# One layer of latent attention, state-space mixing and a squared-ReLU MLP

A Trainium2 kernel in raw Bass, and a series of changes to it. Each change is traced through the code, then its result is given.

The kernel runs one layer over 576 tokens: 512 prefill tokens and eight sequences of eight tokens that read a paged cache. The sync engine streams weight blocks into the two slots of `wraw`; the scalar engine copies each block's high part to `whi`, the GpSimd engine subtracts to get `wlo`, and the tensor engine adds three products per block into `acc[g % 2]`, which the vector engine empties. Between the input and output blocks come the state-space part, eight attention heads over the prefill tokens, and a loop over the eight sequences that fetches 16 pages each. The MLP runs in four quarters, with `ru`, `us`, `uH` and `uL` passed between the vector, scalar, GpSimd and tensor engines. Buffers sit at fixed offsets and share bytes across phases, and ordering between engines comes from counted semaphores.

## The inputs

The reference program's inputs, by name, type and shape:

~~~text
x_prompt: float32 [1, 512, 1024]
x_sample: float32 [8, 8, 1024]
cache_kv_latent: float32 [1, 160, 128, 256]
cache_k_rope: float32 [1, 160, 128, 32]
state_ssm: float32 [1, 8, 8, 64, 128]
state_conv: float32 [1, 8, 3, 1024]
page_table: int32 [8, 16]
norm_attn: float32 [1, 1024]
w_in: float32 [1, 1024, 2216]
q_norm: float32 [1, 384]
kv_norm: float32 [1, 256]
w_uq: float32 [1, 384, 768]
w_uk: float32 [1, 8, 64, 256]
w_uv: float32 [1, 8, 256, 64]
conv_w: float32 [1, 4, 1024]
conv_b: float32 [1, 1024]
dt_bias: float32 [1, 8]
a_log: float32 [1, 8]
d_skip: float32 [1, 8]
ssm_norm: float32 [1, 512]
w_out: float32 [1, 1024, 1024]
norm_mlp: float32 [1, 1024]
w_up: float32 [1, 1024, 4096]
w_down: float32 [1, 4096, 1024]
norm_final: float32 [1024]
~~~

## The kernel

This version passes the check below. Parts that the changes do not touch are left out, as marked.

~~~python
import concourse.bass as bass
from concourse import mybir
from contextlib import ExitStack
P = 128
D = 1024
KT = D // P
TP, NB, TS = 512, 8, 8
SA = NB * TS
T = TP + SA
HALF = T // 2
QL, CL, RP = 384, 256, 32
H, DH = 8, 64
NST = 128
PAST, PAGE = 2048, 128
NPG = PAST // PAGE
POOL = 160
QT_N = TP // P
CONV_K = 4
EPS = 1e-6
SCALE = float(64 + RP) ** -0.5
NEG = -1e30
B_Q, B_KV, B_SP, B_X, B_Z, N_IN = 0, 3, 5, 6, 14, 18
B_OUT = N_IN
B_MLP = B_OUT + 8
N_BLK = B_MLP + 64
QUARTERS = 4
V_GATT, V_GQ, V_GKV, V_CW, V_CB, V_GS, V_GM, V_GF, V_D, V_DTB, V_AL, V_EPS, V_BM, V_QM = (
    0, 8, 11, 13, 45, 53, 57, 65, 73, 77, 78, 79, 80, 88)
NV = 92
C_ID, C_ONE, C_ROT, C_AM, C_TRI, C_NEG, C_SNEG, C_COS, C_SIN, C_SM, C_RST, C_REP, C_RREP = (
    0, 128, 256, 384, 512, 640, 768, 832, 1408, 1984, 2496, 3072, 3584)
NC_ = 3712
PADW = 3 + TP + NB * (3 + TS)
CW = PADW - 3
SB0 = 3 + TP
GOFF = [0, 512, 896, 1152, 1280]
def build(nc, wst, x_d, kv_d, kr_d, h0_d, sc_d, wuq_d, wukT_d, wuk_d, wuv_d, vec_d, con_d, pt_d,
          y_o, c_o, kr_o, sp_o, ss_o, cn_o):
    f32, f32r, i32 = mybir.dt.float32, mybir.dt.float32r, mybir.dt.int32
    ALU, ACT, AX = mybir.AluOpType, mybir.ActivationFunctionType, mybir.AxisListType
    ctx = ExitStack()
    with ctx:
        base = (nc.sbuf_base + 31) // 32 * 32
        room = nc.sbuf_usable_end - base
        def at(name, shape, off, dt=f32):
            size = 4
            for s in shape[1:]:
                size *= s
            assert off + size <= room, (name, off + size, room)
            return nc.alloc_sbuf_tensor_at(name, shape, dt, offset=base + off)
        made = {}
        def sem(name):
            if name not in made:
                made[name] = ctx.enter_context(nc.semaphore(name))
            return made[name]
# ... lines 56 to 105 left out
        QT = at("QT", [96, H, TP], r)
        KTt = at("KTt", [96, H, TP], r + 16384)
        V = at("V", [P, QT_N, 512], r + 32768)
# ... lines 109 to 115 left out
        qabs = at("qabs", [P, 2, 512], o)
        qps = at("qps", [P, 512], o + 4096)
        snew = at("snew", [64, 512], o + 46336)
        c64 = at("c64", [64, 256], o + 50944)
        ckv = [at("ckv0", [P, NPG, CL], 0), at("ckv1", [P, NPG, CL], r)]
        ckr = [at("ckr0", [P, NPG, RP], 16384), at("ckr1", [P, NPG, RP], r + 16384)]
        CTr = at("CTr", [P, 2, PAST], r + 18432)
        KRr = at("KRr", [P, 4, P], r + 34816)
        sS = at("sS", [P, 1088], r + 36864)
        pS = at("pS", [P, 1088], r + 41216)
        mxs = at("mxs", [P, P], r + 48160)
        rm = at("rm", [SA, 1], r + 45824)
        dgm = at("dgm", [SA, SA], r + 45856)
        psm = at("psm", [P, SA], r + 46112)
        rsm = at("rsm", [P, SA], r + 46368)
        qab = at("qab", [P, 2, SA], r + 46624)
        qpb = at("qpb", [P, 4, SA], r + 47136)
        olat = at("olat", [P, 2, 512], o + 6912)
        x2H = at("x2H", [P, KT, T], o, f32r)
        x2L = at("x2L", [P, KT, T], o + 18432, f32r)
        uH = at("uH", [P, KT, T], o + 36864, f32r)
        uL = at("uL", [P, KT, T], o + 55296, f32r)
        ru = [at(f"ru{i}", [P, T], o + 73728 + 2304 * i) for i in range(2)]
        us = [at(f"us{i}", [P, T], o + 78336 + 2304 * i) for i in range(2)]
        r2 = at("r2", [P, T], o + 82944)
        r3 = at("r3", [P, T], o + 85248)
        sq2 = at("sq2", [P, KT, T], o + 87552)
        B = [ctx.enter_context(nc.psum_tensor(f"bank{i}", [P, 2, 512], f32)) for i in range(2)] + \
            [ctx.enter_context(nc.psum_tensor(f"bank{i}", [P, 512], f32)) for i in range(4, 8)]
        acc = [B[0], B[1]]
        b4, b5, b6, b7 = B[2:]
        ident = con[:, C_ID:C_ID + P]
# ... lines 148 to 153 left out
        def halves(ap):
            return ap.rearrange("p (a n) -> p a n", a=2)
        def samp(ap, w=TS):
            return ap[:, SB0:SB0 + NB * (3 + TS)].rearrange("p (b w) -> p b w", w=3 + TS)
        block = ctx.enter_context(nc.Block())
        @block.sync
        def _(sp):
            def ring(g):
                if g >= 2:
                    sp.wait_ge(sem("w_split"), g - 1)
                sp.dma_start(wraw[g % 2][:], wst[g, :, :].rearrange("p (k n) -> p k n", k=KT)
                             ).then_inc(sem(f"w_arrived{g % 2}"), 16)
# ... lines 166 to 169 left out
            def pages(b, u):
                for j in range(NPG):
                    page = sp.value_load(ptb[0:1, b * NPG + j:b * NPG + j + 1] if isinstance(b, int)
                                         else ptb[0:1, bass.ds(b * NPG + j, 1)], min_val=0, max_val=POOL - 1)
                    sp.dma_start(ckv[u][:, j, :], kv_d[bass.ds(page, 1), :, :].rearrange("a p n -> (a p) n")
                                 ).then_inc(sem(f"cache_arrived{u}"), 16)
                    sp.dma_start(ckr[u][:, j, :], kr_d[bass.ds(page, 1), :, :].rearrange("a p n -> (a p) n")
                                 ).then_inc(sem(f"cache_arrived{u}"), 16)
# ... lines 178 to 193 left out
            for c in range(4):
                sp.wait_ge(sem("y_ready"), 2 * c + 2)
                sp.dma_start(y_o[:, 2 * c:2 * c + 2, :], sq2[:, 2 * c:2 * c + 2, :]).then_inc(sem("out_y"), 16)
            for name in ("out_c", "out_kr", "out_cn", "out_sp", "out_ss"):
                sp.wait_ge(sem(name), 16)
            sp.wait_ge(sem("out_y"), 64)
        @block.gpsimd
        def _(pool):
            def low(g):
                pool.wait_ge(sem("w_high"), g + 1)
                pool.tensor_tensor(wlo[g % 2][:], wraw[g % 2][:], whi[g % 2][:].bitcast(f32),
                                   ALU.subtract).then_inc(sem("w_split"), 1)
# ... lines 206 to 228 left out
            for b in range(NB):
                pool.tensor_scalar(bms[:, b, :], bnat[0:SA, 4, :], vec[0:SA, V_BM + b:V_BM + b + 1], 1.0,
                                   ALU.mult, ALU.mult).then_inc(sem("bms_ready"), 1)
            for j in range(4):
                pool.wait_ge(sem("oh_ready"), j + 1)
                pool.tensor_tensor(catL[:, 4 + j, :], xc[:, j, :], catH[:, 4 + j, :].bitcast(f32), ALU.subtract
                                   ).then_inc(sem("ol_ready"), 1)
            pool.wait_ge(sem("kr_ready"), 1)
            pool.wait_ge(sem("q_evac"), 1)
            for h in range(H):
                m = pool.tensor_copy(KTt[64:96, h, :], krR[64:96, 0:TP])
            m.then_inc(sem("krope_ready"), 1)
            def spread(q):
                return pool.tensor_tensor(qpb[:], q.rearrange("p (a n) -> p a n", a=1).to_broadcast([P, 4, SA]),
                                          vec[:, V_QM:V_QM + 4].rearrange("p (a n) -> p a n", n=1)
                                          .to_broadcast([P, 4, SA]), ALU.mult)
            pool.wait_ge(sem("qabs_ready"), 2)
            pool.wait_ge(sem("qps_ready"), 1)
            pool.wait_ge(sem("attn_low"), 4)
            pool.tensor_copy(qab[:], qabs[:, :, 0:SA])
            spread(qps[:, 0:SA]).then_inc(sem("qb_ready"), 1)
            with pool.Fori(1, NB) as b:
                pool.wait_ge(sem("s_mm"), b)
                pool.tensor_copy(qab[:], qabs[:, :, bass.ds(b * SA, SA)])
                spread(qps[:, bass.ds(b * SA, SA)]).then_inc(sem("qb_ready"), 1)
            for d in range(KT):
                low(B_OUT + 2 + d)
                pool.wait_ge(sem("x2_squared"), d + 1)
                if d == 1:
                    pool.tensor_tensor(r2[:], sq2[:, 0, :], sq2[:, 1, :], ALU.add).then_inc(sem("pool_sum"), 1)
                elif d > 1:
                    pool.wait_ge(sem("pool_sum"), d - 1)
                    pool.tensor_tensor(r2[:], r2[:], sq2[:, d, :], ALU.add
                                       ).then_inc(sem("pool_sum" if d < KT - 1 else "x2_summed"), 1)
            pool.wait_ge(sem("x2_root"), 1)
            pool.tensor_copy(us[0][:, 0:1], vec[:, V_EPS:V_EPS + 1]).then_inc(sem("ul_ready"), 2)
            def low_at(g, u):
                pool.wait_ge(sem("w_high"), g + 1)
                pool.tensor_tensor(wlo[u][:], wraw[u][:], whi[u][:].bitcast(f32), ALU.subtract
                                   ).then_inc(sem("w_split"), 1)
            def low_hidden(n, u, slot):
                dst = uL[:, bass.ds(slot, 1), :].rearrange("p a n -> p (a n)")
                hi_ = uH[:, bass.ds(slot, 1), :].rearrange("p a n -> p (a n)").bitcast(f32)
                pool.wait_ge(sem("ru_free"), n + 3)
                pool.wait_ge(sem("uh_ready"), n + 1)
                pool.tensor_tensor(dst, us[u][:], hi_, ALU.subtract).then_inc(sem("ul_ready"), 1)
            def pool_quarter(q, last):
                g0 = q * 16 + B_MLP
                with pool.Fori(0, 4) as j:
                    for u in range(2):
                        low_at(g0 + 2 * j + 2 + u, u)
                        low_hidden(q * 8 + 2 * j + u, u, 2 * j + u)
                with pool.Fori(0, 3 if last else 4) as j:
                    for u in range(2):
                        low_at(g0 + 2 * j + 10 + u, u)
            with pool.Fori(0, QUARTERS - 1) as q:
                pool_quarter(q, False)
            pool_quarter(QUARTERS - 1, True)
            for d in range(KT):
# ... lines 288 to 290 left out
                elif d > 1:
                    pool.wait_ge(sem("pool_sum3"), d - 1)
                    pool.tensor_tensor(r2[:], r2[:], sq2[:, d, :], ALU.add
                                       ).then_inc(sem("pool_sum3" if d < KT - 1 else "x3_summed"), 1)
        @block.scalar
        def _(act):
            chain = [0]
            def link(ins):
                chain[0] += 1
                ins.then_inc(sem("act_chain"), 1)
                act.wait_ge(sem("act_chain"), chain[0])
            def high(g):
                act.wait_ge(sem(f"w_arrived{g % 2}"), 16 * (g // 2 + 1))
                if g >= 2:
                    act.wait_ge(sem("gemm_done"), g - 1)
                act.activation(whi[g % 2][:], wraw[g % 2][:], ACT.Copy).then_inc(sem("w_high"), 1)
# ... lines 307 to 322 left out
            act.activation(rx[:, HALF:T], b5[:, 0:HALF], ACT.Sqrt, scale=1.0 / D,
                           bias=vec[:, V_EPS:V_EPS + 1]).then_inc(sem("x_root"), 1)
            act.wait_ge(sem("x_split"), 2 * KT)
            act.wait_ge(sem("x_squared"), KT)
            act.dma_start(h0T[:], h0_d).then_inc(sem("h0_arrived"), 16)
            act.dma_start(scv[:], sc_d).then_inc(sem("sc_arrived"), 16)
            for g in range(2, N_IN + 2):
# ... lines 330 to 339 left out
                if g == 7:
# ... lines 341 to 343 left out
                    act.activation(rq[:, HALF:T], b5[:, 0:HALF], ACT.Sqrt, scale=1.0 / QL,
                                   bias=vec[:, V_EPS:V_EPS + 1]).then_inc(sem("q_root"), 1)
                    act.wait_ge(sem("q_summed"), 2)
                    act.activation(rk[:, 0:HALF], b6[:, 0:HALF], ACT.Sqrt, scale=1.0 / CL,
                                   bias=vec[:, V_EPS:V_EPS + 1])
                    act.activation(rk[:, HALF:T], b7[:, 0:HALF], ACT.Sqrt, scale=1.0 / CL,
                                   bias=vec[:, V_EPS:V_EPS + 1]).then_inc(sem("q_root"), 1)
                    act.wait_ge(sem("evac"), B_SP + 1)
                    link(act.activation(dw[0][32:40, :], krw[32:40, :], ACT.Abs, bias=vec[32:40, V_DTB:V_DTB + 1]))
                    link(act.activation(dw[1][32:40, :], dw[0][32:40, :], ACT.Exp, scale=-1.0))
                    act.activation(dw[1][32:40, :], dw[1][32:40, :], ACT.Ln, bias=1.0).then_inc(sem("dt_ln"), 1)
                    act.activation(vec[32:40, V_AL:V_AL + 1], vec[32:40, V_AL:V_AL + 1], ACT.Exp
                                   ).then_inc(sem("dt_ln"), 1)
                if g == 9:
                    act.wait_ge(sem("dt_end"), 2)
                    act.activation(dw[1][32:40, :], dw[0][32:40, :], ACT.Exp).then_inc(sem("dt_decay"), 1)
                    act.wait_ge(sem("acs_ready"), 1)
                    act.activation(pack[96:104, :], acs[32:40, :], ACT.Exp).then_inc(sem("dt_decay"), 1)
                if g >= 9 and g - 9 < KT:
                    c = g - 9
                    act.wait_ge(sem("conv_done"), c + 1)
                    act.activation(xc[:, c, 0:TP], cacc[c % 2][:, 0:TP], ACT.Silu)
                    act.activation(xc[:, c, TP:T].rearrange("p (b w) -> p b w", w=TS),
                                   samp(cacc[c % 2])[:, :, 0:TS], ACT.Silu).then_inc(sem("silu_done"), 1)
            act.wait_ge(sem("c_ready"), 2)
            act.wait_ge(sem("kr_ready"), 1)
            act.wait_ge(sem("evac"), N_IN)
            act.activation(z[:], z[:], ACT.Silu).then_inc(sem("z_silu"), 1)
# ... lines 372 to 397 left out
            for j in range(4):
                act.wait_ge(sem("o_ready"), j + 1)
                act.activation(catH[:, 4 + j, :], xc[:, j, :], ACT.Copy).then_inc(sem("oh_ready"), 1)
            act.dma_start(c_o, cT[:]).then_inc(sem("out_c"), 16)
            act.dma_start(kr_o, krR[0:RP, :]).then_inc(sem("out_kr"), 16)
            act.wait_ge(sem("cn_copied"), 2 * KT)
            act.dma_start(cn_o, cn[:]).then_inc(sem("out_cn"), 16)
            act.wait_ge(sem("spo_ready"), 1)
            act.dma_start(sp_o, spo[:]).then_inc(sem("out_sp"), 16)
            act.wait_ge(sem("hn_ready"), NB)
            act.dma_start(ss_o, h0T[:]).then_inc(sem("out_ss"), 16)
            act.wait_ge(sem("q_evac"), 1)
            for u in range(8):
# ... lines 411 to 418 left out
            def by_sequence(ap):
                return ap.rearrange("p (b h t) -> p h b t", b=NB, h=H)
            def by_head(ap):
                return ap.rearrange("p (h b t) -> p h b t", b=NB, h=H)
            act.wait_ge(sem("qps_mm"), 1)
            act.activation(by_sequence(qps[:]), by_head(b7[:]), ACT.Copy).then_inc(sem("qps_ready"), 1)
            act.wait_ge(sem("qabs_mm"), 1)
            for k in range(2):
# ... lines 427 to 432 left out
            def exps(h):
                c = 4 * (h % 2)
                act.wait_ge(sem("nm_ready"), h + 1)
                if h >= 2:
                    act.wait_ge(sem("pt_mm"), h - 1)
                for i in range(QT_N):
                    m = act.activation(Pm[h % 2][:, off[i]:off[i + 1]], sbank[i][:, 0:P * (i + 1)], ACT.Exp,
                                       bias=mx[:, 8 + c + i:9 + c + i], scale=SCALE,
                                       accum_out=mx[:, 16 + c + i:17 + c + i])
                m.then_inc(sem("p_exp"), 1)
# ... lines 443 to 467 left out
            def probs(b, u, nxt):
                if nxt:
                    ct_out(b + 1, 1 - u, range(9), True)
                act.wait_ge(sem("shift_ready"), b + 1)
                act.activation(pS[:, 0:1024], sS[:, 0:1024], ACT.Exp, scale=SCALE)
                act.activation(pS[0:SA, 1024:1088], sS[0:SA, 1024:1088], ACT.Exp, scale=SCALE
                               ).then_inc(sem("sp_exp"), 1)
# ... lines 475 to 487 left out
            act.wait_ge(sem("x2_sum_mm"), 1)
            act.activation(r3[:, 0:HALF], b4[:, 0:HALF], ACT.Sqrt, scale=1.0 / D, bias=vec[:, V_EPS:V_EPS + 1])
            act.activation(r3[:, HALF:T], b5[:, 0:HALF], ACT.Sqrt, scale=1.0 / D,
                           bias=vec[:, V_EPS:V_EPS + 1]).then_inc(sem("x2_root"), 1)
            act.activation(ru[0][:, 0:1], vec[:, V_EPS:V_EPS + 1], ACT.Copy).then_inc(sem("ru_free"), 2)
            def high_at(g, u, pair):
                act.wait_ge(sem(f"w_arrived{u}"), pair * 16 + 16)
                act.wait_ge(sem("gemm_done"), g - 1)
                act.activation(whi[u][:], wraw[u][:], ACT.Copy).then_inc(sem("w_high"), 1)
            def square(n, u, g):
                act.wait_ge(sem("evac"), g + 1)
                act.wait_ge(sem("ul_ready"), n + 1)
                act.activation(us[u][:], ru[u][:], ACT.Square).then_inc(sem("ru_free"), 1)
            def act_quarter(q, last):
                g0 = q * 16 + B_MLP
                with act.Fori(0, 4) as j:
                    for u in range(2):
                        high_at(g0 + 2 * j + 2 + u, u, q * 8 + j + B_MLP // 2 + 1)
                        square(q * 8 + 2 * j + u, u, g0 + 2 * j + u)
                with act.Fori(0, 3 if last else 4) as j:
                    for u in range(2):
                        high_at(g0 + 2 * j + 10 + u, u, q * 8 + j + B_MLP // 2 + 5)
            with act.Fori(0, QUARTERS - 1) as q:
                act_quarter(q, False)
            act_quarter(QUARTERS - 1, True)
            for d in range(KT):
# ... lines 514 to 517 left out
            act.activation(r3[:, HALF:T], b5[:, 0:HALF], ACT.Sqrt, scale=1.0 / D,
                           bias=vec[:, V_EPS:V_EPS + 1]).then_inc(sem("x3_root"), 1)
        @block.vector
        def _(dve):
            chain = [0]
            def link(ins):
                chain[0] += 1
                ins.then_inc(sem("dve_chain"), 1)
                dve.wait_ge(sem("dve_chain"), chain[0])
            dve.wait_ge(sem("vec_arrived"), 16)
            for k in range(KT):
                if k % 2 == 0:
                    dve.wait_ge(sem(f"x_arrived{k // 2}"), 16)
                g = vec[:, V_GATT + k:V_GATT + k + 1]
                dve.tensor_scalar(catH[:, k, :], xT[:, k, :], g, None, ALU.mult).then_inc(sem("x_split"), 1)
                dve.wait_ge(sem("x_split"), 2 * k + 1)
                dve.scalar_tensor_tensor(catL[:, k, :], xT[:, k, :], g, catH[:, k, :].bitcast(f32),
# ... lines 535 to 538 left out
            def evac(g, out):
                dve.wait_ge(sem("gemm_done"), g + 1)
                return dve.tensor_tensor(out, acc[g % 2][:, :, 0:HALF], halves(rx[:]), ALU.mult)
            for g in range(N_IN):
# ... lines 543 to 555 left out
                elif g < B_Z:
# ... lines 557 to 564 left out
                    A = acc[g % 2]
# ... lines 566 to 644 left out
            def diag_rows(h):
                dve.wait_ge(sem("rows_done"), h + 1)
                if h >= 2:
                    dve.wait_ge(sem("ex_done"), h - 1)
                dve.tensor_tensor(dgn[h % 2][:], acc[0][:, h % 2, :].rearrange("p (a n) -> p a n", a=4),
                                  neg.rearrange("p (a n) -> p a n", a=1).to_broadcast([P, 4, P]),
                                  ALU.add).then_inc(sem("diag_ready"), 1)
            def take_y(j):
                dve.wait_ge(sem("y_mm"), 2 * j + 2)
                dve.scalar_tensor_tensor(xc[:, j, 0:TP], xc[:, j, 0:TP], vec[:, V_D + j:V_D + j + 1],
                                         acc[1][:, j % 2, :], ALU.mult, ALU.add).then_inc(sem("y_taken"), 1)
            dve.wait_ge(sem("cb_ready"), 2)
            dve.wait_ge(sem("pn_ready"), 1)
# ... lines 658 to 671 left out
            def heads(ap):
                return ap.rearrange("p (h n) -> p h n", n=1).to_broadcast([SA, H, SA])
# ... lines 674 to 690 left out
            dve.tensor_tensor(xnat[:, 0:4, :].rearrange("p a (h n) -> p a h n", h=H),
                              xnat[:, 0:4, :].rearrange("p a (h n) -> p a h n", h=H),
                              pn[:, 0:4, 64:72].rearrange("p a (h n) -> p a h n", n=1)
                              .to_broadcast([P, 4, H, DH]), ALU.mult).then_inc(sem("xdd_ready"), 1)
            dve.tensor_tensor(xnat[0:SA, 4, :].rearrange("p (h n) -> p h n", h=H),
                              xnat[0:SA, 4, :].rearrange("p (h n) -> p h n", h=H),
                              pn[0:SA, 4, 64:72].rearrange("p (h n) -> p h n", n=1)
                              .to_broadcast([SA, H, DH]), ALU.mult).then_inc(sem("xdd_ready"), 1)
            link(dve.tensor_tensor(ysm[:].rearrange("p a n -> p (a n)"), b5[:, 0:256],
                                   ysm[:].rearrange("p a n -> p (a n)"), ALU.add))
# ... lines 701 to 709 left out
            for b in range(NB):
# ... lines 711 to 718 left out
                if b == 0:
                    dve.wait_ge(sem("sp_mm"), 1)
                    dve.tensor_copy(spo[:], acc[0][:, 0, :]).then_inc(sem("spo_ready"), 1)
            for c in range(2):
                dve.wait_ge(sem("g_root"), c + 1)
# ... lines 724 to 731 left out
            for u in range(6):
                dve.wait_ge(sem("q_mm"), u + 1)
                pr, sa = acc[u % 2][:, 0, :], acc[u % 2][:, 1, 0:SA]
                if u < 4:
                    for e in range(2):
                        rows = slice(64 * e, 64 * e + 64)
                        dve.tensor_tensor(QT[0:64, 2 * u + e, :], pr[rows], rq[rows, 0:TP], ALU.mult)
                        m = dve.tensor_tensor(qs[:, 2 * u + e, :], sa[rows], rq[rows, TP:T], ALU.mult)
                else:
                    dve.tensor_tensor(qp[:, u - 4, 0:TP], pr, rq[:, 0:TP], ALU.mult)
                    m = dve.tensor_tensor(qp[:, u - 4, TP:T], sa, rq[:, TP:T], ALU.mult)
                m.then_inc(sem("q_evac"), 1)
            dve.wait_ge(sem("q_evac"), 6)
            def both(ap):
                return ap.rearrange("p (a n) -> p a n", a=1).to_broadcast([P, 2, ap.shape[1]])
            dve.tensor_tensor(tq[0][:], qp[:], both(cosT), ALU.mult)
            dve.wait_ge(sem("rot_mm"), 1)
            for i in range(2):
                dve.tensor_tensor(tq[1][:, i, 0:TP], (b4, b5)[i][:], sinT[:, 0:TP], ALU.mult)
            link(dve.tensor_tensor(tq[1][:, :, TP:T], b6[:, 0:2 * SA].rearrange("p (a n) -> p a n", a=2),
                                   both(sinT[:, TP:T]), ALU.mult))
            dve.wait_ge(sem("out_cn"), 16)
            dve.tensor_tensor(qrs[:], tq[0][:, :, TP:T], tq[1][:, :, TP:T], ALU.add).then_inc(sem("qrs_ready"), 1)
            for h in range(H):
                rows = slice(RP * (h % 4), RP * (h % 4) + RP)
                dve.tensor_tensor(QT[64:96, h, :], tq[0][rows, h // 4, 0:TP], tq[1][rows, h // 4, 0:TP],
                                  ALU.add).then_inc(sem("qrope_ready"), 1)
            dve.wait_ge(sem("snew_mm"), 1)
            dve.tensor_tensor(snew[:], b5[0:SA, :], con[0:SA, C_SM:C_SM + 512], ALU.add
                              ).then_inc(sem("snew_ready"), 1)
            sbank = [acc[0][:, 0, :], acc[0][:, 1, :], acc[1][:, 0, :], acc[1][:, 1, :]]
            am = con[:, C_AM:C_AM + P]
            def maxima(h):
                c = 4 * (h % 2)
                for i in range(QT_N):
                    dve.wait_ge(sem("score_mm"), 4 * h + i + 1)
                    dve.tensor_tensor(sbank[i][:, P * i:P * i + P], sbank[i][:, P * i:P * i + P], am, ALU.add
                                      ).then_inc(sem("score_masked"), 1)
                for i in range(QT_N):
                    dve.wait_ge(sem("score_masked"), 4 * h + i + 1)
                    m = dve.reduce_max(mx[:, c + i:c + i + 1], sbank[i][:, 0:P * (i + 1)], AX.X, negate=True)
                link(m)
                dve.tensor_scalar(mx[:, 8 + c:12 + c], mx[:, c:c + 4], SCALE, None, ALU.mult
                                  ).then_inc(sem("nm_ready"), 1)
            maxima(0)
            off = [0, 128, 384, 768, 1280]
            for h in range(H):
# ... lines 779 to 781 left out
                for i in range(QT_N):
                    sl = Pm[h % 2][:, off[i]:off[i + 1]]
                    m = dve.tensor_scalar(sl, sl, mx[:, c + i:c + i + 1], None, ALU.mult)
                m.then_inc(sem("p_norm"), 1)
                dve.wait_ge(sem("pt_mm"), h + 1)
# ... lines 787 to 790 left out
                    maxima(h + 1)
                if h % 2 == 1:
                    j = h // 2
                    dve.wait_ge(sem("attn_high"), j + 1)
                    if j == 0:
                        dve.wait_ge(sem("out_sp"), 16)
                    dve.tensor_tensor(catL[:, j, 0:TP], b7[:], catH[:, j, 0:TP].bitcast(f32), ALU.subtract
                                      ).then_inc(sem("attn_low"), 1)
            dve.memset(mxs[:, SA:P], 0.0)
            dve.wait_ge(sem("out_c"), 16)
            with dve.Fori(0, NB) as b:
                sn = snew[:, bass.ds(b * SA, SA)]
                dve.wait_ge(sem("s_mm"), b + 1)
                sc_ = acc[0][:].rearrange("p a (t q) -> p (a t) q", q=SA)
                dve.reduce_max(mxs[:, 0:SA], sc_.rearrange("p t q -> p q t"), AX.X).then_inc(sem("smax_part"), 1)
                dve.wait_ge(sem("smax_part"), b + 1)
                dve.tensor_tensor(mxs[0:SA, 0:SA], mxs[0:SA, 0:SA], sn, ALU.max).then_inc(sem("smax_ready"), 1)
                dve.wait_ge(sem("smax_tr"), b + 1)
                dve.reduce_max(rm[:], b7[0:SA, 0:P], AX.X).then_inc(sem("rm_ready"), 1)
                dve.wait_ge(sem("rm_ready"), b + 1)
                dve.tensor_scalar(dgm[:], ident[0:SA, 0:SA], rm[:], None, ALU.mult).then_inc(sem("sdiag2_ready"), 1)
                dve.wait_ge(sem("smax_mm"), b + 1)
                dve.tensor_copy(mxs[:, 0:SA], b7[:, P:P + SA]).then_inc(sem("mb_ready"), 1)
                dve.wait_ge(sem("mb_ready"), b + 1)
                dve.tensor_tensor(sS[:, 0:1024].rearrange("p (t q) -> p t q", q=SA), sc_,
                                  mxs[:, 0:SA].rearrange("p (a q) -> p a q", a=1).to_broadcast([P, NPG, SA]),
                                  ALU.subtract)
                dve.tensor_tensor(sS[0:SA, 1024:1088], sn, mxs[0:SA, 0:SA], ALU.subtract).then_inc(sem("shift_ready"), 1)
                dve.wait_ge(sem("sp_exp"), b + 1)
                dve.reduce_sum(psm[:], pS[:, 0:1024].rearrange("p (t q) -> p q t", q=SA), AX.X
# ... lines 821 to 825 left out
                dve.reciprocal(rsm[:], b7[:, P:P + SA]).then_inc(sem("rsm_ready"), 1)
                dve.wait_ge(sem("rsm_ready"), b + 1)
                dve.wait_ge(sem("pv_mm"), b + 1)
                dve.tensor_tensor(olat[:, :, bass.ds(b * SA, SA)],
                                  b6[:, 0:2 * SA].rearrange("p (a n) -> p a n", a=2), both(rsm[:]), ALU.mult
                                  ).then_inc(sem("olat_ready"), 1)
            dve.wait_ge(sem("osh_ready"), 1)
            dve.tensor_tensor(catL[:, 0:4, TP:T], b5[:, 0:256].rearrange("p (a n) -> p a n", a=4),
                              catH[:, 0:4, TP:T].bitcast(f32), ALU.subtract).then_inc(sem("osl_ready"), 1)
            dve.wait_ge(sem("out_kr"), 16)
            dve.wait_ge(sem("x_again"), 16)
            for d in range(KT):
                g = B_OUT + d
                dve.wait_ge(sem("gemm_done"), g + 1)
                dve.tensor_tensor(halves(xT[:, d, :]), acc[g % 2][:, :, 0:HALF], halves(xT[:, d, :]), ALU.add
                                  ).then_inc(sem("evac"), 1)
                dve.wait_ge(sem("evac"), g + 1)
                gm = vec[:, V_GM + d:V_GM + d + 1]
                dve.tensor_scalar(x2H[:, d, :], xT[:, d, :], gm, None, ALU.mult).then_inc(sem("x2_split"), 1)
                dve.wait_ge(sem("x2_split"), 2 * d + 1)
                dve.scalar_tensor_tensor(x2L[:, d, :], xT[:, d, :], gm, x2H[:, d, :].bitcast(f32),
                                         ALU.mult, ALU.subtract).then_inc(sem("x2_split"), 1)
            def up_out(n, g, u):
                dve.wait_ge(sem("gemm_done"), g + 1)
                dve.wait_ge(sem("ru_free"), n + 1)
                dve.scalar_tensor_tensor(halves(ru[u][:]), acc[u][:, :, 0:HALF], 0.0, halves(r3[:]),
                                         ALU.max, ALU.mult).then_inc(sem("evac"), 1)
                dve.wait_ge(sem("evac"), g + 1)
            def up_high(n, u, slot):
                dve.tensor_tensor(uH[:, slot, :] if isinstance(slot, int) else
                                  uH[:, bass.ds(slot, 1), :].rearrange("p a n -> p (a n)"),
                                  ru[u][:], ru[u][:], ALU.mult).then_inc(sem("uh_ready"), 1)
            def down_out(g, u, d):
                x_ = xT[:, bass.ds(d, 1), :].rearrange("p a (h n) -> p (a h) n", h=2)
                dve.wait_ge(sem("gemm_done"), g + 1)
                dve.tensor_tensor(x_, acc[u][:, :, 0:HALF], x_, ALU.add).then_inc(sem("evac"), 1)
            dve.wait_ge(sem("x2_root"), 1)
            dve.reciprocal(r3[:], r3[:]).then_inc(sem("r3_ready"), 1)
# ... lines 864 to 878 left out
        def _(pe):
            def gemm(u, xh, xl, order=range(KT), before=None):
                n = 0
                for k in order:
                    if before:
                        before(k)
                    for h in range(2):
                        cols = slice(h * HALF, (h + 1) * HALF)
                        for q, (a, b) in enumerate(((whi, xh), (whi, xl), (wlo, xh))):
                            m = pe.matmul(acc[u][:, h, 0:HALF], a[u][:, k, :], b[:, k, cols],
                                          start=n == 0 and q == 0, stop=n == KT - 1 and q == 2)
                    n += 1
                m.then_inc(sem("gemm_done"), 1)
            def block_ready(g):
                pe.wait_ge(sem("w_split"), g + 1)
                if isinstance(g, int) and g < 2:
                    return
                pe.wait_ge(sem("evac"), g - 1)
            pe.wait_ge(sem("con_arrived"), 16)
            for g in range(N_IN):
                block_ready(g)
                gemm(g % 2, catH, catL,
                     before=(lambda k: pe.wait_ge(sem("x_split"), 2 * k + 2)) if g == 0 else None)
                if g == 0:
                    for k in range(KT):
# ... lines 904 to 961 left out
            def decay_rows(h):
                if h >= 2:
                    pe.wait_ge(sem("ex_done"), h - 1)
                else:
                    pe.wait_ge(sem("evac"), N_IN)
                pe.matmul(acc[0][:, h % 2, :], ident[32:40, 32 + h:33 + h].to_broadcast([8, P]),
                          acs[32:40, 0:TP], start=True, stop=True).then_inc(sem("rows_done"), 1)
# ... lines 969 to 1086 left out
            def scores(h):
                if h == 0:
                    pe.wait_ge(sem("qrope_ready"), H)
                    pe.wait_ge(sem("krope_ready"), 1)
                else:
                    pe.wait_ge(sem("p_exp"), h)
                for i in range(QT_N):
                    pe.matmul(sbank[i][:, 0:P * (i + 1)], QT[:, h, P * i:P * i + P], KTt[:, h, 0:P * (i + 1)],
                              start=True, stop=True).then_inc(sem("score_mm"), 1)
# ... lines 1096 to 1098 left out
            for h in range(H):
# ... lines 1100 to 1111 left out
                    scores(h + 1)
                pe.wait_ge(sem("pt_act"), h + 1)
                pe.wait_ge(sem("pt_dve"), h + 1)
                if h and h % 2 == 0:
                    pe.wait_ge(sem("attn_low"), h // 2)
                for k in range(QT_N):
                    m = pe.matmul(b7[64 * (h % 2):64 * (h % 2) + 64, P * k:TP], V[:, k, 64 * h:64 * h + 64],
                                  PTm[h % 2][:, GOFF[k]:GOFF[k + 1]], start=k == 0, stop=k == 3)
                m.then_inc(sem("o_mm"), 1)
            def turn(u, q):
                bk = (b4, b5)[(u + q) % 2]
                for j in range(4):
                    if q < 8:
                        src = ckv[u][:, 2 * q + j // 2, P * (j % 2):P * (j % 2) + P]
                    else:
                        src = ckr[u][:, 4 * j:4 * j + 4, :].rearrange("p a n -> p (a n)")
                    m = pe.transpose(bk[:, P * j:P * j + P], src, ident)
                m.then_inc(sem("ct_mm"), 1)
            def turns(b, u, qs_, first=False):
                for q in qs_:
                    if q == 0:
                        pe.wait_ge(sem(f"cache_arrived{u}"), 512 * (b // 2 + 1) if isinstance(b, int) else b * 256 + 512 - 256 * u)
                    if not (first and q < 2):
                        pe.wait_ge(sem("ct_evac"), b * 9 + q - 1)
                    turn(u, q)
            def sequence(b, u, nxt):
                pe.wait_ge(sem("ct_evac"), b * 9 + 9)
                pe.wait_ge(sem("qb_ready"), b + 1)
                for a in range(NPG // 4):
                    pe.matmul(acc[0][:, a // 2, 256 * (a % 2):256 * (a % 2) + 256], KRr[:, a, :],
                              qpb[:].rearrange("p a n -> p (a n)"), start=True, stop=False)
                    for t in range(4 * a, 4 * a + 4):
                        for k in range(2):
                            m = pe.matmul(acc[0][:, t // 8, SA * (t % 8):SA * (t % 8) + SA],
                                          CTr[:, k, P * t:P * t + P], qab[:, k, :], start=False, stop=k == 1 and t % 4 == 3)
                m.then_inc(sem("s_mm"), 1)
                if nxt:
                    turns(b + 1, 1 - u, range(0, 3))
                pe.wait_ge(sem("smax_ready"), b + 1)
                pe.transpose(b7[:, 0:P], mxs[:], ident).then_inc(sem("smax_tr"), 1)
                if nxt:
                    turns(b + 1, 1 - u, range(3, 6))
                pe.wait_ge(sem("sdiag2_ready"), b + 1)
                pe.matmul(b7[:, P:P + SA], ones[0:SA, :], dgm[:], start=True, stop=True
                          ).then_inc(sem("smax_mm"), 1)
                if nxt:
                    turns(b + 1, 1 - u, range(6, 9))
                pe.wait_ge(sem("sp_exp"), b + 1)
                for k in range(2):
                    for t in range(NPG):
                        pe.matmul(b6[:, SA * k:SA * k + SA], ckv[u][:, t, P * k:P * k + P],
                                  pS[:, SA * t:SA * t + SA], start=t == 0, stop=False)
                    m = pe.matmul(b6[:, SA * k:SA * k + SA], c64[:, P * k:P * k + P], pS[0:SA, 1024:1088],
                                  start=False, stop=True)
                m.then_inc(sem("pv_mm"), 1)
                pe.wait_ge(sem("psum_ready"), b + 1)
                pe.matmul(b7[:, P:P + SA], ones, psm[:], start=True, stop=True).then_inc(sem("den_mm"), 1)
# ... lines 1169 to 1184 left out
            def heads_ready(k):
                if k < 4:
                    pe.wait_ge(sem("osl_ready"), 1)
            for g in range(B_OUT, B_MLP):
                block_ready(g)
                gemm(g % 2, catH, catL, order=[4, 5, 6, 7, 0, 1, 2, 3], before=heads_ready if g == B_OUT else None)
            def up(g, u, before=None):
                block_ready(g)
                gemm(u, x2H, x2L, before=before)
            def down(g, u, q, first):
                block_ready(g)
                gemm(u, uH, uL, before=(lambda k: pe.wait_ge(sem("ul_ready"), q * 8 + k + 3)) if first else None)
            def quarter(q, peel):
                g0 = q * 16 + B_MLP
                if peel:
                    up(g0, 0, before=lambda k: pe.wait_ge(sem("x2_split"), 2 * k + 2))
                    pe.wait_ge(sem("x2_summed"), 1)
                    for h in range(2):
                        m = pe.matmul((b4, b5)[h][:, 0:HALF], ones, r2[:, h * HALF:(h + 1) * HALF],
                                      start=True, stop=True)
                    m.then_inc(sem("x2_sum_mm"), 1)
                    up(g0 + 1, 1)
                else:
                    up(g0, 0)
                    up(g0 + 1, 1)
                with pe.Fori(1, 4) as j:
                    up(g0 + 2 * j, 0)
                    up(g0 + 2 * j + 1, 1)
                down(g0 + 8, 0, q, True)
                down(g0 + 9, 1, q, False)
                with pe.Fori(1, 4) as j:
                    down(g0 + 2 * j + 8, 0, q, False)
                    down(g0 + 2 * j + 9, 1, q, False)
# ... lines 1218 to 1224 left out
_SHAPES = [((P, KT, T), "y"), ((P, 2, T), "c"), ((RP, T), "kr"), ((P, 512), "ssm_p"),
           ((P, NB, 512), "ssm_s"), ((P, KT, 27), "conv")]
def layouts(i):
    import numpy as np
    c = np.ascontiguousarray
    def blocks(w):
        k, n = w.shape[0] // P, w.shape[1] // P
        return w.reshape(k, P, n, P).transpose(2, 1, 0, 3).reshape(n, P, k * P)
    def columns(v):
        return v.reshape(-1, P).T
# ... lines 1235 to 1245 left out
    vec = np.zeros((P, NV), np.float32)
    vec[:, V_GATT:V_GATT + 8] = columns(i["norm_attn"][0])
    vec[:, V_GQ:V_GQ + 3] = columns(i["q_norm"][0])
    vec[:, V_GKV:V_GKV + 2] = columns(i["kv_norm"][0])
    vec[:, V_CW:V_CW + 32] = i["conv_w"][0].reshape(CONV_K, KT, P).transpose(2, 1, 0).reshape(P, 32)
    vec[:, V_CB:V_CB + 8] = columns(i["conv_b"][0])
    vec[:, V_GS:V_GS + 4] = columns(i["ssm_norm"][0])
    vec[:, V_GM:V_GM + 8] = columns(i["norm_mlp"][0])
    vec[:, V_GF:V_GF + 8] = columns(i["norm_final"])
    vec[:, V_D:V_D + 4] = columns(np.repeat(i["d_skip"][0], DH))
    vec[32:40, V_DTB] = i["dt_bias"][0]
    vec[32:40, V_AL] = i["a_log"][0]
    vec[:, V_EPS] = EPS
    s = np.arange(P)
    for b in range(NB):
        vec[:SA, V_BM + b] = (s[:SA] // TS == b)
    for a in range(4):
        vec[:, V_QM + a] = (s // RP == a)
    return {
        "wst": c(np.concatenate(parts, axis=0)),
        "x": c(x.T.reshape(KT, P, T).transpose(1, 0, 2)),
        "kv": c(i["cache_kv_latent"][0]), "kr": c(i["cache_k_rope"][0]),
        "h0": c(i["state_ssm"][0].reshape(NB, 512, NST).transpose(2, 0, 1)),
        "sc": c(i["state_conv"][0].reshape(NB, 3, KT, P).transpose(3, 2, 0, 1)),
        "wuq": c(wuq.reshape(3, P, 768).transpose(1, 0, 2)),
        "wukT": c(i["w_uk"][0].transpose(2, 0, 1).reshape(2, P, 512).transpose(1, 0, 2)),
        "wuk": c(i["w_uk"][0].transpose(1, 0, 2)),
        "wuv": c(i["w_uv"][0].transpose(1, 0, 2).reshape(2, P, 512).transpose(1, 0, 2)),
        "vec": vec, "con": constants(), "pt": c(i["page_table"].reshape(1, NB * NPG)),
    }
def constants():
# ... lines 1277 to 1292 left out
    pos = np.concatenate([np.arange(TP), np.tile(PAST + np.arange(TS), NB)]).astype(np.float32)
# ... lines 1294 to 1304 left out
def kernel(**inputs):
# ... lines 1306 to 1310 left out
    for name, a in layouts({k: np.asarray(v) for k, v in inputs.items()}).items():
        arrays["in_" + name] = a
        args.append(nc.dram_tensor("in_" + name, a.shape, mybir.dt.from_np(a.dtype), kind="ExternalInput").ap())
    for shape, name in _SHAPES:
        args.append(nc.dram_tensor("out_" + name, shape, mybir.dt.float32, kind="ExternalOutput").ap())
# ... lines 1316 to 1329 left out
~~~

## The check

Each version is built for the chip and then run in the instruction-level simulator with its race detector on. The run must end, and the outputs must be finite and agree with the reference within bounds. A version can fail by a data race (a PSUM bank conflict among them), a semaphore race, a deadlock, NaN or inf, wrong values, a read of memory that it has not written, or a refusal by the build. The simulator fills memory that was never written with NaN and refuses most reads of bytes that still belong to an earlier tile.

## Change 1, to the kernel above

~~~diff
--- before.py
+++ after.py
@@ -35,7 +35,7 @@
 SB0 = 3 + TP
 GOFF = [0, 512, 896, 1152, 1280]
 def build(nc, wst, x_d, kv_d, kr_d, h0_d, sc_d, wuq_d, wukT_d, wuk_d, wuv_d, vec_d, con_d, pt_d,
-          y_o, c_o, kr_o, sp_o, ss_o, cn_o):
+          y_o, c_o, kr_o, sp_o, ss_o, cn_o, stage=99):
     f32, f32r, i32 = mybir.dt.float32, mybir.dt.float32r, mybir.dt.int32
     ALU, ACT, AX = mybir.AluOpType, mybir.ActivationFunctionType, mybir.AxisListType
     ctx = ExitStack()
@@ -261,7 +261,7 @@
                     pool.tensor_tensor(r2[:], r2[:], sq2[:, d, :], ALU.add
                                        ).then_inc(sem("pool_sum" if d < KT - 1 else "x2_summed"), 1)
             pool.wait_ge(sem("x2_root"), 1)
-            pool.tensor_copy(us[0][:, 0:1], vec[:, V_EPS:V_EPS + 1]).then_inc(sem("ul_ready"), 2)
+            pool.tensor_copy(us[0][:, 0:1], vec[:, V_EPS:V_EPS + 1]).then_inc(sem("us_free"), 2)
             def low_at(g, u):
                 pool.wait_ge(sem("w_high"), g + 1)
                 pool.tensor_tensor(wlo[u][:], wraw[u][:], whi[u][:].bitcast(f32), ALU.subtract
@@ -272,6 +272,7 @@
                 pool.wait_ge(sem("ru_free"), n + 3)
                 pool.wait_ge(sem("uh_ready"), n + 1)
                 pool.tensor_tensor(dst, us[u][:], hi_, ALU.subtract).then_inc(sem("ul_ready"), 1)
+                pool.engine_nop().then_inc(sem("us_free"), 1)
             def pool_quarter(q, last):
                 g0 = q * 16 + B_MLP
                 with pool.Fori(0, 4) as j:
@@ -496,7 +497,7 @@
                 act.activation(whi[u][:], wraw[u][:], ACT.Copy).then_inc(sem("w_high"), 1)
             def square(n, u, g):
                 act.wait_ge(sem("evac"), g + 1)
-                act.wait_ge(sem("ul_ready"), n + 1)
+                act.wait_ge(sem("us_free"), n + 1)
                 act.activation(us[u][:], ru[u][:], ACT.Square).then_inc(sem("ru_free"), 1)
             def act_quarter(q, last):
                 g0 = q * 16 + B_MLP
@@ -1118,7 +1119,7 @@
                     m = pe.matmul(b7[64 * (h % 2):64 * (h % 2) + 64, P * k:TP], V[:, k, 64 * h:64 * h + 64],
                                   PTm[h % 2][:, GOFF[k]:GOFF[k + 1]], start=k == 0, stop=k == 3)
                 m.then_inc(sem("o_mm"), 1)
-            def turn(u, q):
+            def turn(n, u, q):
                 bk = (b4, b5)[(u + q) % 2]
                 for j in range(4):
                     if q < 8:
@@ -1133,7 +1134,7 @@
                         pe.wait_ge(sem(f"cache_arrived{u}"), 512 * (b // 2 + 1) if isinstance(b, int) else b * 256 + 512 - 256 * u)
                     if not (first and q < 2):
                         pe.wait_ge(sem("ct_evac"), b * 9 + q - 1)
-                    turn(u, q)
+                    turn(None, u, q)
             def sequence(b, u, nxt):
                 pe.wait_ge(sem("ct_evac"), b * 9 + 9)
                 pe.wait_ge(sem("qb_ready"), b + 1)
@@ -1193,7 +1194,7 @@
                 gemm(u, x2H, x2L, before=before)
             def down(g, u, q, first):
                 block_ready(g)
-                gemm(u, uH, uL, before=(lambda k: pe.wait_ge(sem("ul_ready"), q * 8 + k + 3)) if first else None)
+                gemm(u, uH, uL, before=(lambda k: pe.wait_ge(sem("ul_ready"), q * 8 + k + 1)) if first else None)
             def quarter(q, peel):
                 g0 = q * 16 + B_MLP
                 if peel:
~~~

The change puts the `us` hand-off on a new semaphore `us_free`, incremented by a `pool.engine_nop()` after each `low_hidden` subtraction, rebases `down`'s `ul_ready` wait, and adds unused parameters to `build` and `turn`. Two things are to be checked: whether each `us_free` increment comes only after the subtraction has finished reading `us[u]`, and whether `ul_ready` at `q * 8 + k + 1` means slot `k` of `uL` is written.

`low_hidden` issues the subtraction that reads `us[u]`, then `pool.engine_nop()`, which carries the `us_free` increment. The Trainium skill's GPSIMD Engine Reference says that a core starts the next instruction only after finishing its share of the one in front, and that an instruction completes when all eight cores are done. An engine nop, unlike a sequencer nop, reaches the engine, so this one completes after every core has read its partitions of `us[u]`. The opening copy adds 2, so `square` passes at n = 0 and 1. At n = 2, which rewrites `us[0]`, it needs 3, which takes the nop of subtraction 0. In general n + 1 needs the subtractions through n - 2, the last user of that slot.

`ul_ready` now counts subtractions only. Slot `2 * j + u` is written by number `q * 8 + 2 * j + u`, so slot `k` is complete at count `q * 8 + k + 1`, which is exactly what `down` waits for. The value 2 left both sides together.

The body of `turn` never reads `n`, and `stage` has a default.

Verdict: it passes the check.

Result: the version passed the check.

## Change 2, on top of change 1

~~~diff
--- before.py
+++ after.py
@@ -360,6 +360,8 @@
                     act.activation(dw[1][32:40, :], dw[0][32:40, :], ACT.Exp).then_inc(sem("dt_decay"), 1)
                     act.wait_ge(sem("acs_ready"), 1)
                     act.activation(pack[96:104, :], acs[32:40, :], ACT.Exp).then_inc(sem("dt_decay"), 1)
+                if 10 <= g < 10 + KT:
+                    silu(g - 10) if False else None
                 if g >= 9 and g - 9 < KT:
                     c = g - 9
                     act.wait_ge(sem("conv_done"), c + 1)
@@ -798,7 +800,6 @@
                     dve.tensor_tensor(catL[:, j, 0:TP], b7[:], catH[:, j, 0:TP].bitcast(f32), ALU.subtract
                                       ).then_inc(sem("attn_low"), 1)
             dve.memset(mxs[:, SA:P], 0.0)
-            dve.wait_ge(sem("out_c"), 16)
             with dve.Fori(0, NB) as b:
                 sn = snew[:, bass.ds(b * SA, SA)]
                 dve.wait_ge(sem("s_mm"), b + 1)
@@ -833,7 +834,6 @@
             dve.wait_ge(sem("osh_ready"), 1)
             dve.tensor_tensor(catL[:, 0:4, TP:T], b5[:, 0:256].rearrange("p (a n) -> p a n", a=4),
                               catH[:, 0:4, TP:T].bitcast(f32), ALU.subtract).then_inc(sem("osl_ready"), 1)
-            dve.wait_ge(sem("out_kr"), 16)
             dve.wait_ge(sem("x_again"), 16)
             for d in range(KT):
                 g = B_OUT + d
~~~

The change removes the vector engine's waits on `out_c` and `out_kr` and adds to the scalar engine's block loop a conditional expression that names `silu` under `if False`. Two things are to be checked: whether writes over the bytes of `cT` remain ordered after the `out_c` DMA's read, and whether writes over the bytes of `krR` remain ordered after the `out_kr` DMA's read.

The outgoing DMAs of the scalar engine stand in the order `c_o`, `kr_o`, `cn_o`, `sp_o`, `ss_o`. The outermost size of `c_o`, `cn_o` and `sp_o` is 128, so each occupies all 16 DMA engines. An engine's increment is a strongly ordered write that lands after all earlier writes of that engine. When `out_cn` stands at 16, every engine has landed its part of `c_o`, so `cT` has been read. The vector engine waits for that value just before writing `qrs`, and all eight heads lie between there and the removed `out_c` line. Whatever followed that line follows the `out_cn` wait too.

The `kr_o` DMA reads `krR[0:RP, :]`, 32 partitions and therefore 16 engines, and is issued ahead of `cn_o` and `sp_o`. The vector engine's wait on `out_cn`, and its wait on `out_sp` at `j == 0`, both show this read finished, and both precede the removed `out_kr` line.

The added statement takes its `None` branch because the condition is the constant `False`; `silu` is not called and nothing is emitted.

Verdict: it passes the check.

Result: the version passed the check.

## Change 3, on top of change 2

~~~diff
--- before.py
+++ after.py
@@ -24,9 +24,9 @@
 B_MLP = B_OUT + 8
 N_BLK = B_MLP + 64
 QUARTERS = 4
-V_GATT, V_GQ, V_GKV, V_CW, V_CB, V_GS, V_GM, V_GF, V_D, V_DTB, V_AL, V_EPS, V_BM, V_QM = (
-    0, 8, 11, 13, 45, 53, 57, 65, 73, 77, 78, 79, 80, 88)
-NV = 92
+V_GATT, V_GQ, V_GKV, V_CW, V_CB, V_GS, V_GM, V_GF, V_D, V_DTB, V_AL, V_EPS, V_BM = (
+    0, 8, 11, 13, 45, 53, 57, 65, 73, 77, 78, 79, 80)
+NV = 88
 C_ID, C_ONE, C_ROT, C_AM, C_TRI, C_NEG, C_SNEG, C_COS, C_SIN, C_SM, C_RST, C_REP, C_RREP = (
     0, 128, 256, 384, 512, 640, 768, 832, 1408, 1984, 2496, 3072, 3584)
 NC_ = 3712
@@ -123,13 +123,13 @@
         KRr = at("KRr", [P, 4, P], r + 34816)
         sS = at("sS", [P, 1088], r + 36864)
         pS = at("pS", [P, 1088], r + 41216)
-        mxs = at("mxs", [P, P], r + 48160)
+        mxs = at("mxs", [P, P], r + 47392)
         rm = at("rm", [SA, 1], r + 45824)
         dgm = at("dgm", [SA, SA], r + 45856)
         psm = at("psm", [P, SA], r + 46112)
         rsm = at("rsm", [P, SA], r + 46368)
         qab = at("qab", [P, 2, SA], r + 46624)
-        qpb = at("qpb", [P, 4, SA], r + 47136)
+        qpb = at("qpb", [P, SA], r + 47136)
         olat = at("olat", [P, 2, 512], o + 6912)
         x2H = at("x2H", [P, KT, T], o, f32r)
         x2L = at("x2L", [P, KT, T], o + 18432, f32r)
@@ -238,19 +238,15 @@
             for h in range(H):
                 m = pool.tensor_copy(KTt[64:96, h, :], krR[64:96, 0:TP])
             m.then_inc(sem("krope_ready"), 1)
-            def spread(q):
-                return pool.tensor_tensor(qpb[:], q.rearrange("p (a n) -> p a n", a=1).to_broadcast([P, 4, SA]),
-                                          vec[:, V_QM:V_QM + 4].rearrange("p (a n) -> p a n", n=1)
-                                          .to_broadcast([P, 4, SA]), ALU.mult)
             pool.wait_ge(sem("qabs_ready"), 2)
             pool.wait_ge(sem("qps_ready"), 1)
             pool.wait_ge(sem("attn_low"), 4)
             pool.tensor_copy(qab[:], qabs[:, :, 0:SA])
-            spread(qps[:, 0:SA]).then_inc(sem("qb_ready"), 1)
+            pool.tensor_copy(qpb[:], qps[:, 0:SA]).then_inc(sem("qb_ready"), 1)
             with pool.Fori(1, NB) as b:
                 pool.wait_ge(sem("s_mm"), b)
                 pool.tensor_copy(qab[:], qabs[:, :, bass.ds(b * SA, SA)])
-                spread(qps[:, bass.ds(b * SA, SA)]).then_inc(sem("qb_ready"), 1)
+                pool.tensor_copy(qpb[:], qps[:, bass.ds(b * SA, SA)]).then_inc(sem("qb_ready"), 1)
             for d in range(KT):
                 low(B_OUT + 2 + d)
                 pool.wait_ge(sem("x2_squared"), d + 1)
@@ -800,6 +796,7 @@
                     dve.tensor_tensor(catL[:, j, 0:TP], b7[:], catH[:, j, 0:TP].bitcast(f32), ALU.subtract
                                       ).then_inc(sem("attn_low"), 1)
             dve.memset(mxs[:, SA:P], 0.0)
+            dve.wait_ge(sem("out_c"), 16)
             with dve.Fori(0, NB) as b:
                 sn = snew[:, bass.ds(b * SA, SA)]
                 dve.wait_ge(sem("s_mm"), b + 1)
@@ -834,6 +831,7 @@
             dve.wait_ge(sem("osh_ready"), 1)
             dve.tensor_tensor(catL[:, 0:4, TP:T], b5[:, 0:256].rearrange("p (a n) -> p a n", a=4),
                               catH[:, 0:4, TP:T].bitcast(f32), ALU.subtract).then_inc(sem("osl_ready"), 1)
+            dve.wait_ge(sem("out_kr"), 16)
             dve.wait_ge(sem("x_again"), 16)
             for d in range(KT):
                 g = B_OUT + d
@@ -1138,13 +1136,12 @@
             def sequence(b, u, nxt):
                 pe.wait_ge(sem("ct_evac"), b * 9 + 9)
                 pe.wait_ge(sem("qb_ready"), b + 1)
-                for a in range(NPG // 4):
-                    pe.matmul(acc[0][:, a // 2, 256 * (a % 2):256 * (a % 2) + 256], KRr[:, a, :],
-                              qpb[:].rearrange("p a n -> p (a n)"), start=True, stop=False)
-                    for t in range(4 * a, 4 * a + 4):
-                        for k in range(2):
-                            m = pe.matmul(acc[0][:, t // 8, SA * (t % 8):SA * (t % 8) + SA],
-                                          CTr[:, k, P * t:P * t + P], qab[:, k, :], start=False, stop=k == 1 and t % 4 == 3)
+                for t in range(NPG):
+                    o_ = acc[0][:, t // 8, SA * (t % 8):SA * (t % 8) + SA]
+                    for k in range(2):
+                        pe.matmul(o_, CTr[:, k, P * t:P * t + P], qab[:, k, :], start=k == 0, stop=False)
+                    rows = slice(RP * (t % 4), RP * (t % 4) + RP)
+                    m = pe.matmul(o_, KRr[rows, t // 4, :], qpb[rows, :], start=False, stop=True)
                 m.then_inc(sem("s_mm"), 1)
                 if nxt:
                     turns(b + 1, 1 - u, range(0, 3))
@@ -1260,8 +1257,6 @@
     s = np.arange(P)
     for b in range(NB):
         vec[:SA, V_BM + b] = (s[:SA] // TS == b)
-    for a in range(4):
-        vec[:, V_QM + a] = (s // RP == a)
     return {
         "wst": c(np.concatenate(parts, axis=0)),
         "x": c(x.T.reshape(KT, P, T).transpose(1, 0, 2)),
~~~

The change shrinks `qpb` to one unmasked copy of `qps`, computes the rope scores with 32-row matmuls per page, moves `mxs` to `r + 47392`, drops `V_QM`, and restores the `out_c` and `out_kr` waits. Two things are to be checked: whether each page's three matmuls, full-height and 32-row, accumulate correctly in their shared `acc[0]` bank, and whether `mxs` at its new offset is disjoint from every live buffer.

Each page issues two full-height matmuls with `start=k == 0`, then one with `start=False, stop=True`. A later page's start clears the written-bits of the whole bank, but the earlier page's group is closed and its data stays, so the flags alone give the right sums. The stationary rows are another matter: page 0 uses `KRr[0:32]`, page 1 uses `KRr[32:64]`. These are different row tiles of the array. Both write 64 columns on all 128 partitions, and pages 0 to 7 fill exactly one 2 KiB bank of `acc[0]`.

The Trainium skill's PSUM page says that different row tiles may not access one bank at the same time, that software must order them, and that four or more columns raise a collision. Between the 32-row matmuls of pages 0 and 1 stand only page 1's full-height matmuls, and no semaphore wait. The bank conflict arises at page 1 of the first sequence.

`qpb` now covers `r + 47136` to 47392 and `mxs` 47392 to 47904, so these do not overlap. Only `spread` read `V_QM`.

Verdict: it fails with a data race.

Result: the version failed with a data race.

~~~text
PsumBankConflict: PSUM bank conflict (core 0): PE WRITE(bank0) and the earlier PE WRITE(bank0) both use PSUM bank 0, partitions 0-31, and nothing orders them: the earlier instruction is PE instruction #1343 and engine PE is only synchronized with PE instructions through #1340. PSUM collision: two Tensor Engine matmuls from different row tiles (stationary operands at SBUF partitions 0 and 32, tiling mode 32x128) write the same PSUM bank quadrant (partitions 0-127 and 0-127) without ordering. The PE array runs different row tiles of one tiling mode concurrently; on trn2 this is NRT error 1004 (PSUM_COLLISION) at 4 or more fp32 columns per matmul and silently wrong sums at 1-2 columns. Order the two with a semaphore wait, or put them on different banks. (neuron-cc's scheduler fences such pairs, in a pass concourse does not run; Tile serializes the accesses to each PSUM bank.)
[cut]
~~~
